# A change to a kernel

A Trainium2 kernel in Tile. Each change is traced through the code before it is run; then its result is given, and at the end why.

## The inputs

From the reference program:

~~~python
D_MODEL = 1024
BATCH = 1
SEQ = 256
DEPTH = 1
HEAD_DIM = 64
FOX_HEADS = 8
NSA_HEADS = 8
NSA_KV_HEADS = 2
CMP_BLOCK = 32
CMP_STRIDE = 16
CMP_HIDDEN = 256
SLC_BLOCK = 64
SLC_TOPK = 16
WINDOW = 512
Q_BLOCK = 128
N_GROUPS = 4
EXPERTS_PER_GROUP = 4
N_EXPERTS = N_GROUPS * EXPERTS_PER_GROUP
TOP_K_IN_GROUP = 2
D_EXPERT = 512
RMS_EPS = 1e-6
NEG_INF = -1e30
FORCE_SCORE = 1e4
FOX_W = FOX_HEADS * HEAD_DIM
NSA_W = NSA_HEADS * HEAD_DIM
NSA_KV_W = NSA_KV_HEADS * HEAD_DIM
IN_COLS = (FOX_W, FOX_W, FOX_W, FOX_HEADS,
           NSA_W, NSA_KV_W, NSA_KV_W, NSA_KV_W, NSA_KV_W, NSA_KV_W, NSA_KV_W, 3 * NSA_HEADS,
           D_MODEL, D_MODEL)
D_IN = sum(IN_COLS)
kernel_name = "hybrid_fox_nsa_hiermoe_block"
_drawn_inputs = setup_inputs
def setup_inputs(seed: int = 0) -> dict:
    key = jax.random.key(seed)
    ks = jax.random.split(key, 26)
    L = DEPTH
    def nrm(k, shape, scale):
        return jax.random.normal(k, shape, jnp.float32) * scale
    def gain(k, shape):
        return 1.0 + 0.02 * jax.random.normal(k, shape, jnp.float32)
    cmp_in = CMP_BLOCK * HEAD_DIM
    return {
        "x": nrm(ks[0], (BATCH, SEQ, D_MODEL), 1.0),
        "norm_mix_g": gain(ks[1], (L, D_MODEL)),
        "w_in": nrm(ks[2], (L, D_MODEL, D_IN), D_MODEL ** -0.5),
        "b_forget": jnp.linspace(1.0, 6.0, FOX_HEADS, dtype=jnp.float32)[None, :] + nrm(ks[3], (L, FOX_HEADS), 0.1),
        "fox_q_g": gain(ks[4], (L, HEAD_DIM)),
        "fox_k_g": gain(ks[5], (L, HEAD_DIM)),
        "nsa_q_g": gain(ks[6], (L, HEAD_DIM)),
        "nsa_k_g": gain(ks[7], (L, HEAD_DIM)),
        "cmp_k_w1": nrm(ks[8], (L, cmp_in, CMP_HIDDEN), cmp_in ** -0.5),
        "cmp_k_w2": nrm(ks[9], (L, CMP_HIDDEN, HEAD_DIM), CMP_HIDDEN ** -0.5),
        "cmp_k_pos": nrm(ks[10], (L, CMP_BLOCK, HEAD_DIM), 0.1),
        "cmp_v_w1": nrm(ks[11], (L, cmp_in, CMP_HIDDEN), cmp_in ** -0.5),
        "cmp_v_w2": nrm(ks[12], (L, CMP_HIDDEN, HEAD_DIM), CMP_HIDDEN ** -0.5),
        "cmp_v_pos": nrm(ks[13], (L, CMP_BLOCK, HEAD_DIM), 0.1),
        "w_fox_up": nrm(ks[14], (L, FOX_W, D_MODEL), FOX_W ** -0.5),
        "w_nsa_up": nrm(ks[15], (L, NSA_W, D_MODEL), NSA_W ** -0.5),
        "w_out": nrm(ks[16], (L, D_MODEL, D_MODEL), D_MODEL ** -0.5),
        "norm_ffn_g": gain(ks[17], (L, D_MODEL)),
        "w_group": nrm(ks[18], (L, D_MODEL, N_GROUPS), D_MODEL ** -0.5),
        "b_group": nrm(ks[19], (L, N_GROUPS), 0.01),
        "w_router": nrm(ks[20], (L, D_MODEL, N_EXPERTS), D_MODEL ** -0.5),
        "b_router": nrm(ks[21], (L, N_EXPERTS), 0.01),
        "w_gate": nrm(ks[22], (L, N_EXPERTS, D_MODEL, D_EXPERT), D_MODEL ** -0.5),
        "w_up": nrm(ks[23], (L, N_EXPERTS, D_MODEL, D_EXPERT), D_MODEL ** -0.5),
        "w_down": nrm(ks[24], (L, N_EXPERTS, D_EXPERT, D_MODEL), D_EXPERT ** -0.5),
    }
def setup_inputs(seed=0):
    import zlib
    import numpy as np
    out = dict(_drawn_inputs(seed))
    spreads = {}
    factors = {'norm_mix_g': 5.052,
     'fox_q_g': 8.0,
     'fox_k_g': 8.0,
     'nsa_q_g': 8.0,
     'nsa_k_g': 8.0,
     'cmp_k_pos': 5.161,
     'b_group': 46.36,
     'b_router': 55.927,
     'cmp_v_pos': 8.0,
     'norm_ffn_g': 8.0}
    for name, (base, spread) in spreads.items():
        noise = np.random.default_rng([zlib.crc32(name.encode()), seed]).standard_normal(out[name].shape)
        drawn = base * np.exp(spread * noise) if base else spread * noise
        out[name] = __import__('jax').numpy.asarray(drawn.astype(out[name].dtype))
    for name, factor in factors.items():
        out[name] = (out[name] * factor).astype(out[name].dtype)
    return out
~~~

## The kernel

This version passes the check below. Parts that the changes do not touch are left out, as marked.

~~~python
from contextlib import ExitStack
import concourse.bass as bass
import concourse.tile as tile
from concourse import mybir
from concourse.masks import make_identity
from concourse._compat import with_exitstack
F32 = mybir.dt.float32
F32R = mybir.dt.float32r
BF16 = mybir.dt.bfloat16
I32 = mybir.dt.int32
AF = mybir.ActivationFunctionType
ALU = mybir.AluOpType
# ... lines 13 to 19 left out
NS = (5, 8, 2, 1, 1, 1)
FINE = 4
LATE = 3, 10, 11
CAP = FULL = 64
C_FQ, C_FK, C_FV, C_FF, C_NQ, C_KC, C_KW, C_GA, C_GB = 0, 512, 1024, 1536, 1544, 2056, 2568, 2848, 3872
@with_exitstack
def block_kernel(ctx, tc, a, out, dbg=None):
    nc = tc.nc
    V, A, G, T = nc.vector, nc.scalar, nc.gpsimd, nc.tensor
    stages = [ctx.enter_context(ExitStack()) for _ in range(7)]
    keep = ctx.enter_context(tc.tile_pool(name="keep", bufs=1))
    ps = ctx.enter_context(tc.tile_pool(name="ps", bufs=1, space=PSUM))
    names = {"o": ["o0"], "tp": ["tp0", "tp1"], "s": ["s0", "s1"], "z": ["z0", "z1", "z2"]}
    mws = [ctx.enter_context(tc.tile_pool(name="mw0", bufs=1, side="right"))]
# ... lines 34 to 39 left out
    at = stages[1].enter_context(tc.tile_pool(name="at", bufs=1, reuse_waits="tile"))
    wk = stages[1].enter_context(tc.tile_pool(name="wk", bufs=2, reuse_waits="tile"))
    def bank(shape, kind, dt=F32):
        tag = names[kind].pop(0)
        names[kind].append(tag)
        return ps.tile(shape, dt, name=tag, tag=tag)
    def bcast(ap, n):
        return bass.AP(tensor=ap.tensor, offset=ap.offset, ap=[[0, 128], [1, n]])
    x_all = keep.tile([128, 2, D], F32, name="x", tag="x")
    x_sb = [x_all[:, t] for t in range(2)]
    gmr = at.tile([16, 128], F32, name="gmr")
    ident = keep.tile([128, 128], F32, name="ident")
    g_row = keep.tile([128, 8], F32, name="g_row")
    dist = at.tile([128, 256], F32, name="dist")
    w_in = a["w_in"][0].rearrange("(k p) n -> p k n", p=128)
    gT = keep.tile([128, 16], F32, name="gT")
    g_mix, g_ffn = gT[:, 0:8], gT[:, 8:16]
    tiles = {}
    nslot = [0]
    slots_ = []
    rest = []
    first = []
    def add_slots(pool, n):
        for _ in range(n):
            slots_.append((pool, f"m{len(slots_)}"))
    def load_expert(i):
        pr, m, c, e = i // 12, i // 4 % 3, i // 2 % 2, i % 2
        j, fine = i - sum(l < i for l in LATE), False
        if i in LATE:
            w = (wk, rt, lw)[LATE.index(i)].tile([128, 4, 512], F32, name="wl", tag=("gh", "yy", "wl")[LATE.index(i)])
        else:
            pool, tag = slots_[j % len(slots_)]
            fine = 0 <= j - len(slots_) < FINE
            w = first[j - len(slots_)] if fine else pool.tile([128, 4, 512], F32, name=tag, tag=tag)
            if j < FINE:
                first.append(w)
        src = a[("w_gate", "w_up", "w_down")[m]][0, 2 * pr + e]
        if m < 2:
            src = src.rearrange("(p k) n -> p k n", p=128)[:, c * 4:c * 4 + 4]
        elif pr < 7:
            src = src.rearrange("(p k) n -> p k n", p=128)[:, 2 * c:2 * c + 2]
            w = w.rearrange("p a b -> p (a b)").rearrange("p (k n) -> p k n", k=2)
        else:
            src = src.rearrange("(k p) n -> p k n", p=128)[:, :, c * 512:c * 512 + 512]
        if i >= 90:
            rest.append((w, src))
            parts = () if e == 0 else ((0, 2), (2, 4)) if i < 95 else ((0, 2), (2, 3), (3, 4))
            for k0, k1 in parts:
                for w_, src_ in rest:
                    nc.sync.dma_start(out=w_[:, k0:k1], in_=src_[:, k0:k1])
            if e == 1:
                rest.clear()
        else:
            K = w.shape[1]
            for k0, k1 in ((0, K // 2), (K // 2, K)) if fine else ((0, K),):
                nc.sync.dma_start(out=w[:, k0:k1], in_=src[:, k0:k1])
        tiles.setdefault((2 * pr + e, m), {})[c] = w
# ... lines 97 to 104 left out
    def rms_ops(r):
        v, y, u, v4, v16 = (r[:, i:i + 1] for i in range(5))
        nw = [lambda w=w: V.scalar_tensor_tensor(u, y, w, y, op0=ALU.mult, op1=ALU.mult) for w in (v, v4, v16)]
        ny = lambda: V.scalar_tensor_tensor(y, u, 3.0, y, op0=ALU.subtract, op1=ALU.mult)
# ... lines 109 to 111 left out
    def split(Ht, Lt, src, eng=None):
        A.activation(Ht, src, AF.Copy)
        (eng or V).tensor_tensor(Lt, src, Ht.bitcast(F32), op=ALU.subtract)
    npc = {"wH": 1, "wL": 1, "raw": -1}
# ... lines 116 to 122 left out
    line = []
# ... lines 124 to 129 left out
        for _ in range(n):
            P = next_of("load")
            if P:
                P["raw"] = raw_of()
                nc.sync.dma_start(out=P["raw"], in_=P["ap"])
    def hi():
        P = next_of("hi")
        if P:
            P["H"] = piece_of("wH")
            A.activation(P["H"], P["raw"], AF.Copy)
    def lo(eng=None):
        P = next_of("lo")
        if P:
            P["L"] = piece_of("wL")
            (eng or V).tensor_tensor(P["L"], P["raw"], P["H"].bitcast(F32), op=ALU.subtract)
    def go():
        i = done_["half"]
        done_["half"] += 1
        if i < 2 * len(line):
            P = line[i // 2]
            P["mm"](i % 2, P)
    def row_chunk(ap, K, lH, lL, done):
        p = []
        def mm(k0):
            def f(t, P):
                if k0 == 0:
                    p.append(bank([128, 512], "z"))
                ts = slice(t * 128, t * 128 + 128)
                for k in (k0, k0 + 1):
                    T.matmul(p[t], lH[k // 4][:, k % 4, ts], P["H"][:, k - k0], start=(k == 0), stop=False)
                    T.matmul(p[t], lH[k // 4][:, k % 4, ts], P["L"][:, k - k0], start=False, stop=False)
                    T.matmul(p[t], lL[k // 4][:, k % 4, ts], P["H"][:, k - k0], start=False, stop=(k == K - 1))
                if k0 == K - 2:
                    done(t, p[t])
            return f
        for k0 in range(0, K, 2):
            line.append({"ap": ap[:, k0:k0 + 2], "mm": mm(k0)})
    hH = [pool.tile([128, 4, S], F32R, name="hH", tag="hH") for pool in (act0, act)]
    hL = [pool.tile([128, 4, S], F32R, name="hL", tag="hL") for pool in (act0, act)]
    st = at.tile([128, 2, 5], F32, name="st")
    rstd = at.tile([128, 2], F32, name="rstd")
    nrstd = at.tile([128, 2], F32, name="nrstd")
    spare = [mws[0].tile([128, 2, D], F32, name=f"m{i}", tag=f"m{i}") for i in range(5)]
    cdup = spare[0][:, 1].rearrange("p (t a e d) -> p t a e d", t=2, a=4, e=2)
    kraw = at.tile([128, 2, 2, 2, 64], F32, name="kraw")
    kss = at.tile([128, 2, 2, 2], F32, name="kss")
    v_s = at.tile([128, 2, 128], F32, name="v_s")
    v_w = at.tile([128, 2, 128], F32, name="v_w")
    warmer = keep.tile([128, 256], BF16, name="warmer")
    cold = bank([128, 512], "z")
    with tc.manual_schedule():
        nc.sync.dma_start(out=x_sb[0], in_=a["x"][0, 0:128, :])
        nc.sync.dma_start(out=gmr[0:8], in_=a["norm_mix_g"][0].rearrange("(c p) -> c p", p=128))
        nc.sync.dma_start(out=gmr[8:16], in_=a["norm_ffn_g"][0].rearrange("(c p) -> c p", p=128))
        WA = []
        for k in range(0, 8, 2):
            r = raw_of()
            Ht = piece_of("wH")
            nc.sync.dma_start(out=r, in_=w_in[:, k:k + 2, C_KC:C_KC + 512])
            if k == 0:
                nc.sync.dma_start(out=x_sb[1], in_=a["x"][0, 128:256, :])
            WA.append((Ht, r))
        rawB = []
        for i in range(2):
            r = spare[2 + i].rearrange("p a n -> p (a n)")[:, 0:1152].rearrange("p (k n) -> p k n", k=4)
            for c0, c1, c in ((C_KW, C_KW + 280, 0), (C_FF, C_FF + 8, 280)):
                nc.sync.dma_start(out=r[:, :, c:c + c1 - c0], in_=w_in[:, 4 * i:4 * i + 4, c0:c1])
            rawB.append(r)
        make_identity(nc, ident)
        G.iota(dist, pattern=[[-1, 256]], base=128, channel_multiplier=1, allow_small_or_imprecise_dtypes=True)
        dcmp = at.tile([128, 2, 16], F32, name="dcmp")
        G.iota(dcmp, pattern=[[128, 2], [-16, 16]], base=-31, channel_multiplier=1, allow_small_or_imprecise_dtypes=True)
        selv = at.tile([128, 8], F32, name="selv")
        for i in range(4):
            G.iota(selv[32 * i:32 * i + 32], pattern=[[-3, 8]], base=0, channel_multiplier=1, allow_small_or_imprecise_dtypes=True)
        hm = at.tile([128, 8], F32, name="hm")
        G.iota(hm, pattern=[[-16, 8]], base=0, channel_multiplier=1, allow_small_or_imprecise_dtypes=True)
        slot = keep.tile([128, CAP], F32, name="slot")
        G.iota(slot, pattern=[[1, CAP]], base=-1000, channel_multiplier=0, allow_small_or_imprecise_dtypes=True)
        pmc = at.tile([128, 128], F32, name="pmc")
        G.iota(pmc, pattern=[[1, 128]], base=0, channel_multiplier=-1, allow_small_or_imprecise_dtypes=True)
        small = at.tile([36, 128], F32, name="small")
        for i, nm in enumerate(("fox_q_g", "fox_k_g", "nsa_q_g", "nsa_k_g")):
            nc.sync.dma_start(out=small[32 + i:33 + i], in_=bass.AP(tensor=a[nm].tensor, offset=a[nm].offset, ap=[[64, 1], [0, 2], [1, 64]]))
        for i, nm in enumerate(("cmp_k_pos", "cmp_v_pos")):
            nc.sync.dma_start(out=small[16 * i:16 * i + 16], in_=a[nm][0].rearrange("(j e) d -> j (e d)", e=2))
        bfo = at.tile([128, 8], F32, name="bfo")
        nc.sync.dma_start(out=bfo, in_=bcast(a["b_forget"], 8))
        w2 = at.tile([128, 2, 2, 64], F32, name="w2")
        for i, nm in enumerate(("cmp_k_w2", "cmp_v_w2")):
            nc.sync.dma_start(out=w2[:, i], in_=a[nm][0].rearrange("(c p) d -> p c d", p=128))
        wr = keep.tile([128, 8, 20], F32, name="wr")
        nc.sync.dma_start(out=wr[:, :, 0:4], in_=a["w_group"][0].rearrange("(k p) n -> p k n", p=128))
        nc.sync.dma_start(out=wr[:, :, 4:20], in_=a["w_router"][0].rearrange("(k p) n -> p k n", p=128))
        nc.sync.dma_start(out=g_row, in_=a["norm_ffn_g"][0].rearrange("(p k) -> p k", k=8))
        brt = keep.tile([128, 20], F32, name="brt")
        nc.sync.dma_start(out=brt[:, 0:4], in_=bcast(a["b_group"], 4))
        nc.sync.dma_start(out=brt[:, 4:20], in_=bcast(a["b_router"], 16))
        V.memset(warmer, 1.0)
        V.memset(st, 0.0)
        A.activation(nrstd, st[:, 0, 0:2], AF.Exp)
        def heat(n):
            for i in range(n):
                T.matmul(cold[:, 0:256], warmer[:, 0:128], warmer, start=True, stop=True, skip_group_check=True)
        heat(16)
        p = bank([128, 512], "o")
        T.transpose(p[:, :16], gmr, ident[:16, :16])
        A.activation(gT, p[:, :16], AF.Copy)
        hp = {}
        def flip(k):
            hp[k] = bank([128, 256], ("tp", "s")[k % 2])
# ... lines 241 to 243 left out
        def norm(src, k, ts):
            A.activation(hH[k // 4][:, k % 4, ts], src, AF.Copy, scale=g_mix[:, k:k + 1])
            V.scalar_tensor_tensor(hL[k // 4][:, k % 4, ts], src, g_mix[:, k:k + 1], hH[k // 4][:, k % 4, ts].bitcast(F32), op0=ALU.mult, op1=ALU.subtract)
# ... lines 247 to 254 left out
        def flip1(t):
            h = [bank([128, 128], ("tp", "s")[k]) for k in range(2)]
# ... lines 257 to 279 left out
        for k in range(2, 8, 2):
# ... lines 281 to 285 left out
            LA.append(piece_of("wL"))
# ... lines 287 to 304 left out
        for t in range(2):
            p, rs1 = pA[t], rstd[:, t:t + 1]
            A.activation(cdup[:, t], p[:, 0:256].rearrange("p (a d) -> p a d", a=4)[:, :, None, :].to_broadcast([128, 4, 2, 64]), AF.Copy, scale=rs1)
            A.activation(kraw[:, 0, t], p[:, 256:384].rearrange("p (g d) -> p g d", g=2), AF.Copy, scale=rs1)
            A.activation(v_s[:, t], p[:, 384:512], AF.Copy, scale=rs1)
    identb = keep.tile([128, 128], BF16, name="identb")
    V.tensor_copy(identb, ident)
    cmask = at.tile([128, 256], F32, name="cmask")
    V.tensor_scalar(cmask, dist, 0.0, BIG, op0=ALU.is_lt, op1=ALU.mult)
# ... lines 314 to 323 left out
    V.tensor_scalar(mcmp, dcmp, 0.0, BIG, op0=ALU.is_lt, op1=ALU.mult)
# ... lines 325 to 330 left out
    V.tensor_scalar(selt, selv, 2.5, None, op0=ALU.is_lt)
# ... lines 332 to 338 left out
    V.tensor_scalar(hmt, hm, 15.5, None, op0=ALU.is_lt)
    V.tensor_scalar(hm, hm, -0.5, None, op0=ALU.is_gt)
    V.tensor_tensor(hm, hm, hmt, op=ALU.mult)
    if FULL < CAP:
        V.memset(slot[:, FULL:], -1.0)
    before = keep.tile([128, 128], BF16, name="before")
    V.tensor_scalar(before, pmc, 0.0, None, op0=ALU.is_gt)
    V.scalar_tensor_tensor(before, identb, -1000.0, before, op0=ALU.mult, op1=ALU.add)
    oneb = warmer[:, 0:128]
    half = keep.tile([128, 2, 3], F32, name="half")
# ... lines 349 to 352 left out
    p = bank([128, 512], "tp")
# ... lines 354 to 361 left out
    V.tensor_scalar(hrstd, rstd, 0.5, None, op0=ALU.mult)
# ... lines 363 to 373 left out
    order = [i for i in range(96) if i not in LATE]
# ... lines 375 to 380 left out
    def qk_heads(qT, gain):
# ... lines 382 to 394 left out
        def turned(t):
            p = bank([128, 4, 128], "tp")
            for j in range(4):
                T.transpose(p[:, j], st_["raw"][t][:, 2 * j:2 * j + 2].rearrange("p a d -> p (a d)"), ident)
            A.activation(qT[:, :, t * 128:t * 128 + 128], p, AF.Copy, scale=gain)
        def done(t, p):
# ... lines 401 to 403 left out
            A.activation(st_["raw"][t], p.rearrange("p (h d) -> p h d", h=8), AF.Copy, scale=rstd[:, t:t + 1])
            if t == 0:
                bg.append(lambda: squares(0))
# ... lines 407 to 416 left out
    def fv_done(t, p):
        A.activation(v_f[:, t], p, AF.Copy, scale=rstd[:, t:t + 1])
# ... lines 419 to 427 left out
    def mix_turn(hf, t):
        p = bank([128, 4, 128], "tp")
# ... lines 430 to 433 left out
    def nsa_unit(pr, b):
# ... lines 435 to 440 left out
        return dict(scores=scores, more=[[alibi[:, 2 * pr + i, 128:256], alibi[:, 2 * pr + i]] for i in range(2)],
                    gate=ng[:, :, 2 * pr:2 * pr + 2, 1 + b].rearrange("p t h -> p h t"),
                    vs=[[vb[:, k, g * 64:g * 64 + 64] for k in range(2)]] * 2, first=b == 0, cmp=pr if b else None, out=oB if b else None, pr=pr)
    def fox_unit(pr):
# ... lines 445 to 453 left out
        return dict(scores=scores, more=[[cmask[:, 128:256], cmask]] * 2, gate=None,
                    vs=[[v_f[:, k, (2 * pr + i) * 64:(2 * pr + i) * 64 + 64] for k in range(2)] for i in range(2)], first=True, cmp=None, out=oA, pr=pr)
# ... lines 456 to 471 left out
    def u_norm(u):
        V.reciprocal(u["sm"], u["sm"])
        if u["gate"] is not None:
# ... lines 475 to 479 left out
    def u_turn(u):
        u["PT"] = []
        for i in range(2):
            p = bank([128, 384], "tp")
# ... lines 484 to 486 left out
            A.activation(PT, p, AF.Copy)
            u["PT"].append(PT)
    def u_av(u):
        if u["first"]:
            obank[0] = bank([128, 256], "o")
        o, last = obank[0], u["out"] is not None
        u["o"] = o
        for k, c, cs in ((0, slice(0, 256), slice(0, 256)), (1, slice(256, 384), slice(128, 256))):
            for i in (1, 0):
                T.matmul(o[64 * i:64 * i + 64, cs], u["vs"][i][k], u["PT"][i][:, c], start=(u["first"] and k == 0),
                         stop=(last and k == 1 and u["cmp"] is None), tile_position=(0, 64 * i), skip_group_check=True)
    def u_out(u):
        if u["out"] is None:
            return
        o = u["o"]
        if u["cmp"] is not None:
            T.matmul(o, vblk[:, 2 * u["pr"]:2 * u["pr"] + 2].rearrange("p a d -> p (a d)"), pcT, start=False, stop=True, skip_group_check=True)
        u["ob"] = wk.tile([128, S], F32, name="ob")
        A.activation(u["ob"], o, AF.Copy)
    def u_parts(u):
        if u["out"] is not None:
            split(u["out"][0][:, u["pr"]], u["out"][1][:, u["pr"]], u["ob"])
    for c0, done in ((C_NQ, qk_heads(nqT, gq_nsa)), (C_FQ, qk_heads(fqT, gq_fox)), (C_GA, gate_done(0, 0)), (C_FK, qk_heads(fkT, gk_fox)),
                     (C_FV, fv_done), (C_GA + 512, gate_done(0, 1)), (C_GB, gate_done(1, 0)), (C_GB + 512, gate_done(1, 1))):
        row_chunk(w_in[:, :, c0:c0 + 512], 8, hH, hL, done)
# ... lines 512 to 517 left out
    for i, c in ((0, 0), (1, 0), (0, 1), (1, 1), (2, 0), (3, 0), (2, 1), (3, 1)):
        WO[i, c] = {"ap": wo[:, 2 * i:2 * i + 2, 512 * c:512 * c + 512]}
        line.append(WO[i, c])
    w1 = [a[nm][0].rearrange("(h j p) f -> p j h f", p=128, h=2) for nm in ("cmp_k_w1", "cmp_v_w1")]
    w1t = {}
    def load_w1(j):
        w1t[j] = []
        for kv in range(2):
# ... lines 526 to 528 left out
            w1t[j].append(r)
    with tc.manual_schedule():
# ... lines 531 to 536 left out
        def splitB(i):
            Ht, Lt = piece_of("wH"), piece_of("wL")
            split(Ht[:, :, :288], Lt[:, :, :288], rawB[i // 2][:, i % 2 * 2:i % 2 * 2 + 2])
            WB.append((Ht, Lt))
# ... lines 541 to 555 left out
        def cdup_turn(i):
            p = bank([128, 2, 256], "tp")
# ... lines 558 to 569 left out
        def mlp(j):
            for jj in range(2):
                for kv in (1, 0):
                    for hf in range(2):
                        o = 64 * hf + 32 * kv
                        T.matmul(ph[o:o + 32, 0:256], blkT[:, kv, hf * 8 + j + jj].rearrange("p g n -> p (g n)"), w1t[j][kv][:, hf, jj],
                                 start=(j + jj == 0), stop=(j + jj == 7), tile_position=(0, o), skip_group_check=True)
# ... lines 577 to 584 left out
        for i in range(2):
            A.activation(cT[:, 2 * i:2 * i + 2], pc[i], AF.Copy)
# ... lines 587 to 591 left out
        for t in range(2):
            p, rs1 = pB[t], rstd[:, t:t + 1]
            A.activation(kraw[:, 1, t], p[:, 0:128].rearrange("p (g d) -> p g d", g=2), AF.Copy, scale=rs1)
            A.activation(v_w[:, t], p[:, 128:256], AF.Copy, scale=rs1)
# ... lines 596 to 605 left out
        def kk_turn(b):
            p = bank([128, 2, 2, 128], "tp")
# ... lines 608 to 610 left out
            A.activation(kSW[:, b], p.rearrange("p g t k -> p g (t k)"), AF.Copy, scale=gk_nsa)
# ... lines 612 to 656 left out
        A.activation(hb, ph[64:128, 0:256], AF.Copy)
# ... lines 658 to 669 left out
        A.activation(ge, ge, AF.Tanh, scale=0.7978845608028654)
# ... lines 671 to 674 left out
        def g_turn():
            p = bank([128, 512], "tp")
# ... lines 677 to 680 left out
        def c_in():
            p = bank([128, 512], "tp")
# ... lines 683 to 687 left out
            A.activation(kcr, p[0:32, 0:64], AF.Copy)
# ... lines 689 to 707 left out
        def c_turn():
            p = bank([128, 512], "tp")
            T.transpose(p[:, 0:32], kcn.rearrange("p a d -> p (a d)"), ident[:32, :32])
            V.tensor_scalar(kcT, p[:, 0:32], gk_nsa, None, op0=ALU.mult)
        def c_scores():
            p = bank([128, 2, 256], "tp")
            for qd in range(2):
                for i in (1, 0, 3, 2):
                    h = 4 * qd + i
                    r = slice(64 * (h % 2), 64 * (h % 2) + 64)
                    T.matmul(p[32 * i:32 * i + 32, qd], kcT[r], nqT[r, h // 2], start=True, stop=True, tile_position=(64 * (h % 2), 32 * i))
            A.activation(scT, p, AF.Copy)
        def c_bias():
            p = bank([128, 2, 2, 4, 2, 16], "tp")
# ... lines 722 to 726 left out
        def c_exp():
            V.tensor_reduce(mc, scf, axis=AX.X, op=ALU.min)
            V.tensor_tensor(scf, scf, mc[:, :, None].to_broadcast([128, 16, 16]), op=ALU.subtract)
# ... lines 730 to 737 left out
        def c_out():
            p = bank([128, 2, 128], "tp")
# ... lines 740 to 742 left out
        def f_log():
            V.scalar_tensor_tensor(fu, fu, -1.0, fe, op0=ALU.add, op1=ALU.subtract)
            V.tensor_tensor(fu, fl, fu, op=ALU.subtract)
            V.scalar_tensor_tensor(fl, ff2, 0.0, fu, op0=ALU.min, op1=ALU.subtract)
        def f_sum():
            p = bank([128, 512], "tp")
# ... lines 749 to 753 left out
            for i in range(3):
# ... lines 755 to 757 left out
                if i < 2:
                    V.tensor_tensor(cum, cum, dk, op=ALU.subtract)
            V.tensor_copy(cpart[:, :, 1], cpart[:, :, 0])
        def f_turn():
            pb = bank([128, 2, 128], "tp", BF16)
# ... lines 763 to 768 left out
        add_slots(mws[0], NS[0])
        units = [nsa_unit(pr, b) for pr in range(4) for b in range(2)] + [fox_unit(pr) for pr in range(4)]
        for n in range(len(units) + 1):
# ... lines 772 to 776 left out
            if w and w["cmp"] is not None:
# ... lines 778 to 788 left out
            if w and w["cmp"] is not None:
# ... lines 790 to 798 left out
            if v and v["cmp"] is None:
# ... lines 800 to 804 left out
            if 3 <= n < 3 + NS[0]:
                load_expert(order[EARLY])
# ... lines 807 to 815 left out
        mws.append(ctx.enter_context(tc.tile_pool(name="mw1", bufs=1, side="right", reuse_waits="tile")))
        add_slots(mws[1], NS[1])
        mixH = [pool.tile([128, 4, S], F32R, name="mixH", tag="hH") for pool in (act0, act)]
        mixL = [pool.tile([128, 4, S], F32R, name="mixL", tag="hL") for pool in (act0, act)]
        for i in range(8):
# ... lines 821 to 827 left out
            if i < NS[1]:
                load_expert(order[EARLY])
# ... lines 830 to 836 left out
    mws.append(ctx.enter_context(tc.tile_pool(name="mw2", bufs=1, side="right", reuse_waits="tile")))
    add_slots(mws[2], NS[2])
# ... lines 839 to 875 left out
    def flip4(t, c):
        p = bank([128, 4, 128], "tp")
# ... lines 878 to 880 left out
    def flip2(i):
        p = bank([128, 2, 128], "tp")
        for j in range(2):
            T.transpose(p[:, j], xm[1][:, (2 * i + j) * 128:(2 * i + j) * 128 + 128], ident)
        A.activation(xT[1][:, 2 * i:2 * i + 2], p, AF.Copy)
    def logits(t, k0, k1):
        for k in range(k0, k1):
# ... lines 888 to 892 left out
    def xparts(i, c0, c1):
        A.activation(by_row(xH[i], c0, c1), eights(xm[i], c0, c1), AF.Copy)
    def xrest(i, c0, c1):
        V.tensor_tensor(by_row(xL[i], c0, c1), eights(xm[i], c0, c1), by_row(xH[i], c0, c1).bitcast(F32), op=ALU.subtract)
    def square(t, c0, c1, i):
        A.activation(junk[:, c0 % 512:c0 % 512 + c1 - c0], xm[t][:, c0:c1], AF.Square, accum_out=ssq[:, t, i:i + 1])
    py = [bank([128, 512], "s") for t in range(2)]
# ... lines 900 to 905 left out
    def more_slots(i, *ended):
        for j in ended:
            stages[j].close()
        mws.append(ctx.enter_context(tc.tile_pool(name=f"mw{i}", bufs=1, side="right", reuse_waits="tile")))
        add_slots(mws[i], NS[i])
    def mm(i, c, t, c0=0, c1=512):
# ... lines 912 to 944 left out
    A.activation(xT[0][:, 0:4], p, AF.Copy)
    p = flip4(1, 0)
    A.activation(xT[1][:, 0:4], p, AF.Copy)
# ... lines 948 to 955 left out
    square(0, 512, 1024, 1)
    for t in range(2):
        V.tensor_scalar(rs[:, t, 5:6], ssq[:, t, 0:1], 1.0 / D, EPS, op0=ALU.mult, op1=ALU.add)
    mm(2, 1, 1, 0, 256)
    mm(3, 1, 1, 0, 256)
    p = flip4(0, 1)
    mm(2, 1, 1, 256, 512)
    A.activation(xT[0][:, 4:8], p, AF.Copy)
    logits(0, 4, 8)
    mm(3, 1, 1, 256, 512)
    evac(1, 512, 768)
    square(1, 512, 768, 1)
    flip2(2)
    xparts(0, 512, 1024)
    xrest(0, 512, 1024)
    V.scalar_tensor_tensor(rs[:, 0, 0:1], ssq[:, 0, 1:2], 1.0 / D, rs[:, 0, 5:6], op0=ALU.mult, op1=ALU.add)
    for i in range(EARLY, sum(NS)):
        load_expert(order[i])
    load_expert(LATE[2])
    with tc.manual_schedule():
        def root_ops(t, i):
            v, y, u, q = (rs[:, t, j:j + 1] for j in range(4))
            return [lambda: A.activation(q, ssq[:, t, i:i + 1], AF.Sqrt, scale=1.0 / D, bias=rs[:, t, 5:6]),
                    lambda: V.reciprocal(y, q),
                    lambda: V.scalar_tensor_tensor(u, y, v, y, op0=ALU.mult, op1=ALU.mult),
                    lambda: V.scalar_tensor_tensor(y, u, 3.0, y, op0=ALU.subtract, op1=ALU.mult)]
        n0, n1, r0, r1 = root_ops(0, 1), root_ops(1, 2), route_ops(0), route_ops(1)
        def run(*fs):
            for f in fs:
                f()
        run(*n0, *r0[:3])
        evac(1, 768, 1024)
        square(1, 768, 1024, 2)
        V.scalar_tensor_tensor(rs[:, 1, 5:6], ssq[:, 1, 1:2], 1.0 / D, rs[:, 1, 5:6], op0=ALU.mult, op1=ALU.add)
        n1[0]()
        run(r0[3])
        warm = bank([128, 512], "z")
        def keep_warm(n):
            for i in range(n):
                T.matmul(warm[:, 0:256], identb, warmer, start=True, stop=True, skip_group_check=True)
        logits(1, 0, 2)
        flip2(3)
        logits(1, 2, 6)
        run(r0[4])
        V.scalar_tensor_tensor(rs[:, 1, 0:1], ssq[:, 1, 2:3], 1.0 / D, rs[:, 1, 5:6], op0=ALU.mult, op1=ALU.add)
        run(r0[5], n1[1], r0[6], n1[2], r0[7], n1[3])
        stages[0].close()
        act = ctx.enter_context(tc.tile_pool(name="act2", bufs=1, reuse_waits="tile"))
        wk = ctx.enter_context(tc.tile_pool(name="wk2", bufs=1, reuse_waits="tile"))
        for i in LATE[:2]:
            load_expert(i)
        slots_.append((keep, "x"))
        xH.append(act.tile([128, D], F32R, name="xH1"))
        xL.append(act.tile([128, D], F32R, name="xL1"))
        xparts(1, 0, 1024)
        load_expert(order[sum(NS)])
        logits(1, 6, 8)
        T.matmul(ros[0][:, 20:36], before, Cb[:, 0], start=True, stop=True)
        keep_warm(8)
        Sr = wk.tile([128, 2, 4 * CAP], F32R, name="one4")
        r1[0]()
        onehot(Sr, 0, 0, 4)
        run(*r1[1:])
        for c in (0, 512):
            xrest(1, c, c + 512)
        xg = wk.tile([128, 8, 256], F32, name="xg")
        parts = [((0,), "s"), ((1,), "tp"), ((2, 3), "tp"), ((4, 5), "z"), ((6, 7), "z")]
        gp = [bank([128, len(ks), 256], nm) for ks, nm in parts]
        def gmm(i, t):
            ks = parts[i][0]
            for j, k in enumerate(ks):
                cs = slice(k * 128, k * 128 + 128)
                T.matmul(gp[i][:, j], xH[t][:, cs], Sr[:, t], start=(t == 0 and j == 0), stop=False, skip_group_check=True)
                T.matmul(gp[i][:, j], xL[t][:, cs], Sr[:, t], start=False, stop=(t == 1), skip_group_check=True)
        def rank1():
            T.matmul(ros[1][:, 20:36], oneb, Cb[:, 0], start=True, stop=False)
            T.matmul(ros[1][:, 20:36], before, Cb[:, 1], start=False, stop=True)
        for i in range(3):
            gmm(i, 0)
        rank1()
        gmm(3, 0)
        onehot(Sr, 1, 0, 4)
        gmm(4, 0)
        pg0 = bank([128, 512], "z")
        def gate0(k):
            for i in range(2):
                T.matmul(pg0[64 * i:64 * i + 64], xg[:, k, 64 * i:64 * i + 64], tiles[i, 0][k // 4][:, k % 4], start=(k == 0), stop=(k == 7),
                         tile_position=(0, 64 * i))
        for i, (ks, _) in enumerate(parts):
            gmm(i, 1)
            for j, k in enumerate(ks):
                if i % 2 == 0:
                    V.tensor_scalar(xg[:, k], gp[i][:, j], g_row[:, k:k + 1], None, op0=ALU.mult)
                else:
                    A.activation(xg[:, k], gp[i][:, j], AF.Copy, scale=g_row[:, k:k + 1])
            if i == 2:
                for k in range(4):
                    gate0(k)
        rank_, lg_, rstd2 = small_([128, 2, 16], "rank_"), small_([128, 2, 20], "lg_"), small_([128, 2], "rstd2")
        for t in range(2):
            V.tensor_copy(rank_[:, t], rank[t])
        V.tensor_copy(lg_, lg)
        V.tensor_scalar(rstd2, rs[:, :, 1], -0.5, None, op0=ALU.mult)
        rank, lg = [rank_[:, t] for t in range(2)], lg_
        for k in range(4, 8):
            gate0(k)
    gl, el = lg[:, :, 0:4], lg[:, :, 4:20].rearrange("p t (g e) -> p t g e", g=4)
    gm = small_([128, 2], "gm")
    V.tensor_reduce(gm, gl, axis=AX.X, op=ALU.max)
    pc_ = bank([128, 16], "tp")
    for t in range(2):
        T.matmul(pc_, oneb, Cb[:, t], start=(t == 0), stop=(t == 1))
    most = small_([128, 1], "most")
    V.tensor_reduce(most, pc_, axis=AX.X, op=ALU.max)
    mosti = small_([128, 1], "mosti", I32)
    V.tensor_copy(mosti, most)
    ge_ = small_(B4, "ge_")
    V.tensor_tensor(ge_, gl, gm[:, :, None].to_broadcast(B4), op=ALU.subtract)
    A.activation(ge_, ge_, AF.Exp)
    esel = small_(B5, "esel")
    V.tensor_tensor(esel, el, ohg[:, :, :, None].to_broadcast(B5), op=ALU.mult)
    ein = small_(B4, "ein")
    V.tensor_reduce(ein, esel.rearrange("p t g e -> p t e g"), axis=AX.X, op=ALU.add)
    em = small_([128, 2], "em")
    V.tensor_reduce(em, ein, axis=AX.X, op=ALU.max)
    V.tensor_tensor(ein, ein, em[:, :, None].to_broadcast(B4), op=ALU.subtract)
    A.activation(ein, ein, AF.Exp)
    stab = small_([128, 1], "stab")
    A.activation(stab, ein[:, 1, 0:1], AF.Silu)
    cw = small_([128, 2, 17], "cw")
    cw5 = cw[:, :, 0:16].rearrange("p t (g e) -> p t g e", g=4)
    V.tensor_tensor(cw5, Cm, ein[:, :, None, :].to_broadcast(B5), op=ALU.mult)
    ws = small_([128, 2], "ws")
    gs = small_([128, 2], "gs")
    V.tensor_reduce(ws, cw[:, :, 0:16], axis=AX.X, op=ALU.add)
    V.tensor_reduce(gs, ge_, axis=AX.X, op=ALU.add)
    V.tensor_tensor(ws, ws, gs, op=ALU.mult)
    V.reciprocal(ws, ws)
    V.tensor_tensor(cw[:, :, 0:16], cw[:, :, 0:16], ws[:, :, None].to_broadcast([128, 2, 16]), op=ALU.mult)
    V.tensor_copy(cw[:, :, 16], rstd2)
    cres = small_([128, 2, 17], "cres")
    V.tensor_copy(cres, cw)
    cb3 = small_([128, 2, 17, 3], "cb3", BF16)
    for i in range(3):
        V.tensor_copy(cb3[:, :, :, i], cres)
        if i < 2:
            V.tensor_tensor(cres, cres, cb3[:, :, :, i], op=ALU.subtract)
    nxt = [sum(NS) + 1]
    acc = [bank([128, 512], nm) for nm in ("o", "s", "s", "z")]
    names["z"].pop()
    acc = [acc[0:2], acc[2:4]]
    def gather(q):
        xg = wk.tile([128, 8, 256], F32, name="xg")
        Sr = (wk, wk1[0])[q % 2].tile([128, 2, 4 * CAP], F32R, name="one4")
        for t in range(2):
            onehot(Sr, t, 4 * q, 4)
        for k in range(0, 8, 2):
            p = bank([128, 2, 256], "tp")
            for j in range(2):
                cs = slice((k + j) * 128, (k + j) * 128 + 128)
                for i, (X, t) in enumerate(((xH, 0), (xL, 0), (xH, 1), (xL, 1))):
                    T.matmul(p[:, j], X[t][:, cs], Sr[:, t], start=(i == 0), stop=(i == 3))
            V.tensor_tensor(xg[:, k:k + 2], p, g_row[:, k:k + 2, None].to_broadcast([128, 2, 256]), op=ALU.mult)
        return xg
    def slots(pr, Sb):
        p = bank([128, 9], "tp")
        for i, cc in enumerate((2 * pr, 2 * pr + 1, 16)):
            for t in range(2):
                T.matmul(p[:, 3 * i:3 * i + 3], Sb[:, t], cb3[:, t, cc], start=(t == 0), stop=(t == 1))
        c = wk.tile([128, 3], F32, name="csl", bufs=2)
        j6 = wk.tile([128, 6], F32, name="j6", bufs=2)
        V.tensor_tensor_reduce(j6, p[:, 0:6], half.rearrange("p a b -> p (a b)"), 1.0, 0.0, ALU.mult, ALU.add, c[:, 0:1])
        V.tensor_reduce(c[:, 1:2], p[:, 6:9], axis=AX.X, op=ALU.add)
        V.tensor_tensor(c[:, 2:3], c[:, 0:1], c[:, 1:2], op=ALU.mult)
        return c
    def rows(Sb):
        pt = bank([128, 2, 128], "tp", BF16)
        for t in range(2):
            T.transpose(pt[:, t], Sb[:, t], identb)
        ST = wk1[0].tile([128, 2, 128], F32R, name="ST", bufs=3)
        V.tensor_copy(ST, pt)
        return ST
    def proj(w0, w1, xg, o, between=(), after=()):
        p = bank([128, 512], "z")
        for k in range(8):
            for i, w in enumerate((w0, w1)):
                T.matmul(p[64 * i:64 * i + 64], xg[:, k, o + 64 * i:o + 64 * i + 64], w[k // 4][:, k % 4], start=(k == 0), stop=(k == 7),
                         tile_position=(0, 64 * i))
            if k == 3:
                for f in between:
                    f()
            if k == 5:
                for f in after:
                    f()
        return p
    def scatter(yHL, ST, c0, n, first=False, stop=False):
        for t in range(2):
            q = acc[t][c0 // 512][:, c0 % 512:c0 % 512 + n]
            T.matmul(q, ST[:, t], yHL[:, 0, c0:c0 + n], start=first, stop=False, skip_group_check=True)
            T.matmul(q, ST[:, t], yHL[:, 1, c0:c0 + n], start=False, stop=stop, skip_group_check=True)
    def parts(yHL, p, c0, n):
        A.activation(yHL[:, 0, c0:c0 + n], p[:, 0:n], AF.Copy)
        V.tensor_tensor(yHL[:, 1, c0:c0 + n], p[:, 0:n], yHL[:, 0, c0:c0 + n].bitcast(F32), op=ALU.subtract)
    xgs, wk1 = {0: xg}, []
    gh = wk.tile([128, 4, 512], F32, name="gh", tag="gh")
    sg, hid, hdT = gh[:, 0], gh[:, 1], gh[:, 2].rearrange("p (f c) -> p f c", f=4)
    def down(pr, f, p, c0, n=512, both=(0, 1)):
        for i in both:
            w = tiles[2 * pr + i, 2]
            w = w[f // 2][:, f % 2, c0:c0 + n] if pr < 7 else w[c0 // 512][:, f, c0 % 512:c0 % 512 + n]
            T.matmul(p[64 * i:64 * i + 64, 0:n], hdT[:, f, 64 * i:64 * i + 64], w,
                     start=(f == 0), stop=(f == 3), tile_position=(0, 64 * i))
    def ready(pr):
        Sb = wk.tile([128, 2, 2 * CAP], BF16, name="one2")
        for t in range(2):
            onehot(Sb, t, 2 * pr, 2)
        def rest_():
            c = slots(pr, Sb)
            return c, Sb, rows(Sb) if pr else None
        return rest_
    def silu(pg, c):
        A.activation(sg, pg, AF.Silu, scale=c[:, 1:2])
    pg0, later = [pg0], []
    def expert_pair(pr, pend):
        xg, o = xgs[pr // 2], pr % 2 * 128
        if pr == 1:
            pu = proj(tiles[2, 1], tiles[3, 1], xg, o, pre0, [lambda: (pre.append(ready(1)()), silu(pg0[1], pre[0][0])),
                                                               lambda: later.append(ready(2))])
            c, Sb, ST = pre.pop(0)
        elif pr:
            pg = proj(tiles[2 * pr, 0], tiles[2 * pr + 1, 0], xg, o)
            c, Sb, ST = pre.pop()
            silu(pg, c)
            pu = proj(tiles[2 * pr, 1], tiles[2 * pr + 1, 1], xg, o, [lambda: pre.append(ready(pr + 1)())])
        else:
            pu = proj(tiles[0, 1], tiles[1, 1], xg, o, [lambda: pre.append(ready(0)())])
            c, Sb, ST = pre.pop()
            silu(pg0[0], c)
        fours = lambda h: h.rearrange("p (q k) -> p k q", k=4)
        V.scalar_tensor_tensor(hid.rearrange("p (k q) -> p k q", k=4), fours(sg), c[:, 2:3], fours(pu), op0=ALU.mult, op1=ALU.mult)
        if pr == 1:
            pend = pend[0], pend[1][0]
        if pend:
            scatter(*pend, 0, 512, pr == 1)
        if pend and pr % 2 == 1:
            scatter(*pend, 512, 512, pr == 1)
        def turn():
            p = bank([128, 4, 128], "tp")
            for f in range(4):
                T.transpose(p[:, f], hid[:, f * 128:f * 128 + 128], ident)
            A.activation(hdT, p, AF.Copy)
        if pr == 0:
            pg0.append(proj(tiles[2, 0], tiles[3, 0], xg, 128, [turn]))
        else:
            turn()
        if pend and pr % 2 == 0:
            scatter(*pend, 512, 512)
        if pr % 2 == 1:
            xgs[pr // 2 + 1] = gather(pr // 2 + 1)
        if later:
            pre.append(later.pop()())
        y = rt.tile([128, 2, D], F32R, name="y", tag="yy")
        for c0 in (0, 512):
            pd = bank([128, 512], "tp")
            for f in range(4):
                down(pr, f, pd, c0)
            parts(y, pd, c0, 512)
        for i in range(12):
            if nxt[0] < 96 - len(LATE):
                load_expert(order[nxt[0]])
                nxt[0] += 1
        if pr in (2, 4):
            for t in (pr // 4,):
                for hf in range(2):
                    for X in (xH, xL):
                        o = acc[t][hf].rearrange("p (q k) -> p k q", k=8)
                        V.tensor_tensor(o, o, by_row(X[t], hf * 512, hf * 512 + 512).bitcast(F32), op=ALU.add)
        if pr == 0:
            lw_.close()
            wk1.append(ctx.enter_context(tc.tile_pool(name="wk3", bufs=1, side="right", reuse_waits="tile")))
            got = []
            pre0.append(lambda: got.append(rows(Sb)))
            return y, got
        return y, ST
    def last_pair(pend):
        xg, o = xgs[3], 128
        c, Sb, ST = pre.pop()
        pg = proj(tiles[14, 0], tiles[15, 0], xg, o, [lambda c0=c0: scatter(*pend, c0, 512) for c0 in (0, 512)])
        A.activation(sg, pg, AF.Silu, scale=c[:, 1:2])
        pu = [bank([128, 512], nm) for nm in ("z", "tp")]
        def up(k0, k1, h):
            for k in range(k0, k1):
                for i in range(2):
                    T.matmul(pu[h][64 * i:64 * i + 64, 0:256], xg[:, k, o + 64 * i:o + 64 * i + 64],
                             tiles[14 + i, 1][k // 4][:, k % 4, 256 * h:256 * h + 256], start=(k == 0), stop=(k == 7), tile_position=(0, 64 * i))
        for k in range(0, 4):
            up(k, k + 1, 0)
            up(k, k + 1, 1)
        for k in (4, 6):
            up(k, k + 2, 0)
            up(k, k + 2, 1)
        for h in range(2):
            hc = slice(256 * h, 256 * h + 256)
            V.scalar_tensor_tensor(hid[:, hc], sg[:, hc], c[:, 2:3], pu[h][:, 0:256], op0=ALU.mult, op1=ALU.mult)
        p = bank([128, 4, 128], "tp")
        for h in range(2):
            for f in (2 * h, 2 * h + 1):
                T.transpose(p[:, f], hid[:, f * 128:f * 128 + 128], ident)
            A.activation(hdT[:, 2 * h:2 * h + 2], p[:, 2 * h:2 * h + 2], AF.Copy)
        y = rt.tile([128, 2, D], F32R, name="y", tag="yy")
        pd = {c0: bank([128, 512], nm) for c0, nm in ((0, "z"), (512, "z"), (768, "tp"))}
        def leave(t, c0, n, more=None, eng=None):
            o, dst = acc[t][c0 // 512][:, c0 % 512:c0 % 512 + n], res[:, t, c0:c0 + n]
            if more is not None:
                V.tensor_tensor(dst, more, dst, op=ALU.add)
            elif t == 0 or c0:
                A.activation(dst, o, AF.Copy)
            else:
                V.tensor_copy(dst, o)
            (eng or nc.sync).dma_start(out=out[0, t * 128:(t + 1) * 128, c0:c0 + n], in_=dst)
        for f in range(4):
            down(7, f, pd[0], 0)
        parts(y, pd[0], 0, 512)
        for t in range(2):
            A.activation(res[:, t, 768:1024], acc[t][1][:, 256:512], AF.Copy)
        down(7, 0, pd[512], 512, 256, (0,))
        down(7, 0, pd[768], 768, 256, (0,))
# ... lines 1283 to 1285 left out
        down(7, 0, pd[512], 512, 256, (1,))
        down(7, 0, pd[768], 768, 256, (1,))
        for f in range(1, 4):
            for c0 in (512, 768):
                down(7, f, pd[c0], c0, 256)
        parts(y, pd[512], 512, 256)
        scatter(y, ST, 512, 256, stop=True)
        parts(y, pd[768], 768, 256)
        more = [bank([128, 512], nm) for nm in ("z", "tp")]
# ... lines 1295 to 1304 left out
        for pr in range(7):
            pend = expert_pair(pr, pend)
    pool, tag = slots_[nxt[0] % len(slots_)]
# ... lines 1308 to 1311 left out
    with tc.If(n_most > FULL):
        xg = wk.tile([128, 8, 256], F32, name="xg")
        for t in range(2):
            xo = rt.tile([128, D], F32, name="sqx", tag="yy")
            V.tensor_tensor(xo, xH[t].bitcast(F32), xL[t].bitcast(F32), op=ALU.add)
            for k in range(8):
                p = bank([128, 128], "tp")
# ... lines 1319 to 1325 left out
        with tc.For_i(0, 16, 1) as e:
            ws3 = []
            for m, nm in enumerate(("w_gate", "w_up", "w_down")):
                src = a[nm][0][bass.ds(e, 1)].rearrange("o (p k) n -> p (o k) n" if m < 2 else "o (k p) n -> p (o k) n", p=128)
                hs_ = []
                for c in range(2):
                    pool, tag = slots_[2 * m + c]
                    w = pool.tile([128, 4, 512], F32, name=tag, tag=tag)
                    nc.sync.dma_start(out=w, in_=src[:, c * 4:c * 4 + 4] if m < 2 else src[:, :, c * 512:c * 512 + 512])
                    hs_.append(w)
                ws3.append(hs_)
            ce = wk.tile([128, 2], F32, name="ce")
            V.tensor_copy(ce, cof[:, bass.ds(e * 2, 2)])
            for t in range(2):
# ... lines 1340 to 1346 left out
                p = bank([128, 4, 128], "tp")
                for f in range(4):
                    T.transpose(p[:, f], hid[:, f * 128:f * 128 + 128], ident)
                A.activation(hdT, p, AF.Copy)
                for hf in range(2):
                    cs = slice(hf * 512, hf * 512 + 512)
                    p = bank([128, 512], "tp")
                    for f in range(4):
                        T.matmul(p, hdT[:, f], ws3[2][hf][:, f], start=(f == 0), stop=(f == 3))
# ... lines 1356 to 1358 left out
_INS = ["x", "norm_mix_g", "w_in", "b_forget", "fox_q_g", "fox_k_g", "nsa_q_g", "nsa_k_g", "cmp_k_w1", "cmp_k_w2", "cmp_k_pos",
        "cmp_v_w1", "cmp_v_w2", "cmp_v_pos", "w_fox_up", "w_nsa_up", "w_out", "norm_ffn_g", "w_group", "b_group", "w_router",
# ... lines 1361 to 1376 left out
~~~

## The check

Each version is built for the chip and then run in the instruction-level simulator with its race detector on. The run must end, and the outputs must be finite and agree with the reference within bounds. A version can fail by a data race, a semaphore race, a deadlock, NaN or inf, wrong values, a read of memory that it has not written, or a refusal by the build. The simulator fills memory that was never written with NaN and refuses most reads of bytes that still belong to an earlier tile. Tile gives a tile its slot at its first write; tiles of one tag take their slots in the order in which the code first writes them, while other ready work may be reordered; a deadlock over slots is found when the kernel is built.

## Change 1, to the kernel above

~~~diff
--- before.py
+++ after.py
@@ -1004,11 +1004,9 @@
         wk = ctx.enter_context(tc.tile_pool(name="wk2", bufs=1, reuse_waits="tile"))
         for i in LATE[:2]:
             load_expert(i)
-        slots_.append((keep, "x"))
         xH.append(act.tile([128, D], F32R, name="xH1"))
         xL.append(act.tile([128, D], F32R, name="xL1"))
         xparts(1, 0, 1024)
-        load_expert(order[sum(NS)])
         logits(1, 6, 8)
         T.matmul(ros[0][:, 20:36], before, Cb[:, 0], start=True, stop=True)
         keep_warm(8)
@@ -1100,7 +1098,7 @@
         V.tensor_copy(cb3[:, :, :, i], cres)
         if i < 2:
             V.tensor_tensor(cres, cres, cb3[:, :, :, i], op=ALU.subtract)
-    nxt = [sum(NS) + 1]
+    nxt = [sum(NS)]
     acc = [bank([128, 512], nm) for nm in ("o", "s", "s", "z")]
     names["z"].pop()
     acc = [acc[0:2], acc[2:4]]
@@ -1159,12 +1157,27 @@
     xgs, wk1 = {0: xg}, []
     gh = wk.tile([128, 4, 512], F32, name="gh", tag="gh")
     sg, hid, hdT = gh[:, 0], gh[:, 1], gh[:, 2].rearrange("p (f c) -> p f c", f=4)
-    def down(pr, f, p, c0, n=512, both=(0, 1)):
+    hdH = gh[:, 2, 0:256].bitcast(F32R).rearrange("p (f c) -> p f c", f=2)
+    hdL = gh[:, 3, 0:256].bitcast(F32R).rearrange("p (f c) -> p f c", f=2)
+    room = keep.tile([128, 4, 512], F32R, name="room", tag="x")
+    wH = {}
+    def down(pr, f, p, c0, n=512, both=(0, 1), first=None, last=None):
         for i in both:
             w = tiles[2 * pr + i, 2]
             w = w[f // 2][:, f % 2, c0:c0 + n] if pr < 7 else w[c0 // 512][:, f, c0 % 512:c0 % 512 + n]
             T.matmul(p[64 * i:64 * i + 64, 0:n], hdT[:, f, 64 * i:64 * i + 64], w,
-                     start=(f == 0), stop=(f == 3), tile_position=(0, 64 * i))
+                     start=(f == 0) if first is None else first, stop=(f == 3) if last is None else last, tile_position=(0, 64 * i))
+    def two(pr, f, c0):
+        for i in range(2):
+            w, H = tiles[2 * pr + i, 2][0][:, f, c0:c0 + 512], room[:, 2 * f + i]
+            A.activation(H, w, AF.Copy)
+            V.tensor_tensor(w.bitcast(F32R), w, H.bitcast(F32), op=ALU.subtract)
+            wH[f, i] = H, w.bitcast(F32R)
+    def down3(f, p, first=False, last=False):
+        for j, (h, w) in enumerate(((hdH, 0), (hdH, 1), (hdL, 0))):
+            for i in range(2):
+                T.matmul(p[64 * i:64 * i + 64], h[:, f, 64 * i:64 * i + 64], wH[f, i][w], start=(first and j == 0),
+                         stop=(last and j == 2), tile_position=(0, 64 * i))
     def ready(pr):
         Sb = wk.tile([128, 2, 2 * CAP], BF16, name="one2")
         for t in range(2):
@@ -1191,6 +1204,8 @@
             pu = proj(tiles[0, 1], tiles[1, 1], xg, o, [lambda: pre.append(ready(0)())])
             c, Sb, ST = pre.pop()
             silu(pg0[0], c)
+        two(pr, 0, 0)
+        two(pr, 1, 0)
         fours = lambda h: h.rearrange("p (q k) -> p k q", k=4)
         V.scalar_tensor_tensor(hid.rearrange("p (k q) -> p k q", k=4), fours(sg), c[:, 2:3], fours(pu), op0=ALU.mult, op1=ALU.mult)
         if pr == 1:
@@ -1203,7 +1218,9 @@
             p = bank([128, 4, 128], "tp")
             for f in range(4):
                 T.transpose(p[:, f], hid[:, f * 128:f * 128 + 128], ident)
-            A.activation(hdT, p, AF.Copy)
+            A.activation(hdH, p[:, 0:2], AF.Copy)
+            V.tensor_tensor(hdL, p[:, 0:2], hdH.bitcast(F32), op=ALU.subtract)
+            A.activation(hdT[:, 2:4], p[:, 2:4], AF.Copy)
         if pr == 0:
             pg0.append(proj(tiles[2, 0], tiles[3, 0], xg, 128, [turn]))
         else:
@@ -1215,11 +1232,20 @@
         if later:
             pre.append(later.pop()())
         y = rt.tile([128, 2, D], F32R, name="y", tag="yy")
-        for c0 in (0, 512):
-            pd = bank([128, 512], "tp")
-            for f in range(4):
-                down(pr, f, pd, c0)
-            parts(y, pd, c0, 512)
+        pd = bank([128, 512], "tp")
+        down3(0, pd, first=True)
+        down3(1, pd)
+        two(pr, 0, 512)
+        two(pr, 1, 512)
+        down(pr, 2, pd, 0, first=False)
+        down(pr, 3, pd, 0)
+        parts(y, pd, 0, 512)
+        pd = bank([128, 512], "tp")
+        down(pr, 2, pd, 512, first=True)
+        down(pr, 3, pd, 512, last=False)
+        down3(0, pd)
+        down3(1, pd, last=True)
+        parts(y, pd, 512, 512)
         for i in range(12):
             if nxt[0] < 96 - len(LATE):
                 load_expert(order[nxt[0]])
~~~

### Trace

1. Hunks in order.
- Hunk 1 removes `slots_.append((keep, "x"))` and `load_expert(order[sum(NS)])`. `slots_` stays at 5+8+2+1+1+1 = 18 entries instead of 19.
- Hunk 2 starts `nxt` at 18 instead of 19.
- Hunk 3 adds F32R views `hdH` (gh row 2, columns 0:256) and `hdL` (gh row 3, columns 0:256), a tile `room` on keep tag `x`, new flags on `down`, and helpers `two` and `down3`.
- Hunk 4 calls `two` for column half 0 before `hid`.
- Hunk 5 writes `hdH`, `hdL` and `hdT[:, 2:4]` in `turn`.
- Hunk 6 rewrites the down projection in two `tp` banks.

2. Slot rotation. Is any load now waiting for data behind it on the sync queue? The initial loads cover j = 0..17 plus the three LATE tiles, so i = 0..20. Pair 0 reads i = 0..11 and the gate of pair 1, i = 12..15; all are present. After pair 0, j = 18..29 reuse the slots of j = 0..11 (i up to 14), all read already. After pair 1, j = 30..41 reuse j = 12..23. Pair 2 needs j up to 32, which waits on j = 14 (i = 17, pair 1). In general pair p needs j up to 12p+8, which waits on j = 12p-10, a tile of pair p-1. No cycle here.

3. The `fine` test: j = 18..21 give `j - len(slots_)` = 0..3, so `first[0..3]` are used. i = 21 has m = 2, and the rearranged view has K = 2, so the halves are (0,1) and (1,2). Legal.

4. The tail of the loads: after pair 5 `nxt` is 90, and after pair 6 it is 93. i = 92 (j = 89) only appends to `rest`; i = 93 (j = 90), one pair later, issues both. Both writes come before the reads by the last pair. This holds.

5. `pool, tag = slots_[nxt[0] % len(slots_)]`: 93 % 19 was 17; 93 % 18 is now 3, hence (mw0, "m3"). What lives there? The four lines after it are left out, but a new tile of that tag is the evident use, and `res` has no other printed definition. The fallback loop takes `slots_[2 * m + c]`, entries 0..5, which include 3 and did not include 17. If the tile is `res` and the left-out lines 1356 to 1358 accumulate into it, m3 in the loop waits for a tile still to be used in that loop: a slot cycle with bufs=1. The deciding lines are not printed, so this remains a serious possibility, not a certainty.

6. `room`: [128, 4, 512] F32R is 8 KiB, the same as `x_all`, so tag `x` does not grow. The first write is in pair 0, and Tile makes it wait for the accessors of x. Indices `2 * f + i` run 0..3. The second `two` (half 512) is traced after `down3(1, pd)`, so its overwrite follows the reads of half 0. Closed by `down3(1, pd)` standing before `two(pr, 0, 512)`.

7. `two` in place: w is `tiles[2 * pr + i, 2][0][:, f, c0:c0 + 512]`, and for pr < 7 that tile is [128, 2, 1024]; f = 0, 1 fit. A reads w into H; V reads w and H and writes w's own bytes. One-to-one overlap on a two-input op; SBUF operands all start at partition 0, so no quadrant mismatch. The c = 0 tiles of pair 0 are i = 8, 9, loaded up front. The value is w - H, the wanted remainder.

8. `turn`: `hdH` fills columns 0:256 of gh row 2, `hdT[:, 2:4]` fills 256:512. Row 3 has no other printed use in pairs 0..6. `hdL` has one PSUM input and one SBUF input, which VectorE allows. `last_pair` writes all four f of `hdT` before reading them.

9. Accumulation flags, first bank: `down3(0, first=True)` starts on j = 0 for each i; i = 0 and 1 write partitions 0:64 and 64:128, different quadrants. `down(…, 2, first=False)` has stop False; `down(…, 3)` has start False and stop True. Second bank: f = 2 starts for both i, f = 3 has `last=False`, `down3(1, last=True)` stops. The product hdH·wH + hdH·wL + hdL·wH is the usual split. Values are sound.

10. y in pair 0 shares tag `yy` with i = 10 (f = 2, 3). `parts(y, pd, 0, 512)` waits for the half-512 reads of that tile. Those go to another `tp` bank and need only `hdT`; the later `down3` needs `two(512)`, issued on A and V before `parts`. No cycle.

11. Operands of `down3`: lhsT is `h[:, f, 64 * i:64 * i + 64]` in F32R, rhs is `wH[f, i][w]` in F32R, the output is `p[64 * i:64 * i + 64]`, with `tile_position=(0, 64 * i)`. Is a float32r matmul allowed in a 64-column tile at column 64? The printed F32R matmuls (`row_chunk`, `gmm`, `gather`, `scatter`) all write 128 partitions with no `tile_position`. Every column-tiled one whose dtypes are printed (`proj`, `gate0`, the old `down`, `up`) takes F32 operands. The Trainium skill's PSUM page states that float32r matmuls force col_grp to 0xf, all four column strips. A column tile at 64 needs col_grp restricted to the upper two strips, which contradicts the forced mask. The first such instruction is `down3(0, pd, first=True)` in pair 0, i = 1 (i = 0 also asks for half the columns).

12. The skill does not print a refusal message for that combination, so the finding rests on the forced mask and on the mode needing column strips. If the builder checks it, the refusal comes while the instruction is created, before any scheduling.

13. Weighing. The F32R column tile is on every path and met at build in pair 0. The m3 collision of step 5 would be met later in the same build, at scheduling, as a slot deadlock, and depends on unseen lines. Data order, values and uninitialised reads close. The forecast is a refusal by the build over the float32r matmul in a column tile, with deadlock next.

Verdict before the run: the build refuses it (chance of passing: 16 in 100).

### Result

The version deadlocked.

~~~text
DeadlockException: Deadlock detected!
Tile m3_4077 (needed by I-4078, InstDMACopy from kernel.py::1360) is waiting for a slot of tag 'm3' (without tag= or offset=, a tile's tag is its name) of pool 'mw0' (bufs=1); all of that tag's slots are held by res_3858.
Tile z2_4124 (needed by I-4133, InstMatmult from kernel.py::1370) is waiting for a slot of tag 'z2' (without tag= or offset=, a tile's tag is its name) of pool 'ps' (bufs=1); all of that tag's slots are held by z2_4086.
If the tiles on a line above must be live at the same time, raise bufs= for their tag or give some of them another tag.
  line 1399, in kernel: with tile.TileContext(nc) as tc:
~~~

## Trying a fix

Step 5 found it: `93 % 18` gives m3, so `res_3858` holds the only buffer that fallback load `m3_4077` wants; the z2 line likely follows. Removing slot 19 set it off. `res` needs a buffer outside entries 0..5; tag "x" is equally large and free after pair 6.

~~~diff
--- before.py
+++ after.py
@@ -1331,5 +1331,5 @@
         for pr in range(7):
             pend = expert_pair(pr, pend)
-    pool, tag = slots_[nxt[0] % len(slots_)]
+    pool, tag = keep, "x"
     res = pool.tile([128, 2, D], F32, name="res", tag=tag)
     with tc.manual_schedule():
~~~

The fallback loop takes only entries 0..5 of `slots_`, so nothing there competes with a `res` on tag `x`. Its predecessor `room` is last read by `down3` in pair 6, before `last_pair` writes `res`, and 8 KiB fits, if `res` likely has that size. The risk is a second fault behind the first: the float32r column tiles that the trace doubted, or a value or race error that only the run shows. That leaves passing likely. Chance of passing: 80 in 100.

The patched version was refused by the build.

~~~text
DOES NOT COMPILE: [INTERNAL_ERROR] [NCC_INLA001] Unhandled exception with message: === BIR verification failed ===
Reason: Instruction output is consumed by FP32r matmult I-2740 but is not rounded to FP32r
Instruction: I-2703
Opcode: Activation
Instruction Source: (Activation: I-2703)Source Kernel "kernel:"File "kernel.py",line 1190
Output index: 0
Argument AP:
Access Pattern: [[2048,128],[1,512]]
Offset: 0
Memory Location: {gh_2667}@SB<0,35552>(128x8192)#Internal DebugInfo: <gh_2667||[128, 4, 512]>
[cut]
~~~

### A second try, on top of the first

The slot deadlock is gone; a build refusal that it hid now shows. I-2703 writes 512 columns of `gh_2667` at offset 0, which is `sg`, as plain F32. FP32r matmul I-2740 reads `hdH` or `hdL` from other columns of that tile, so the test evidently goes by memory location. `hdH = gh[:, 2, 0:256].bitcast(F32R)` set it off. `w.bitcast(F32R)` repeats the slip on weight tiles filled by DMA. Give each FP32r operand of `down3` a tile written only as F32R. `room` is one, and its 8 KiB suffice if one expert's weight pair is held at a time. Zero columns beside the halves give full 128-column matmuls, as in `gather`, which also removes the column tile doubted in step 11.

~~~diff
--- before.py
+++ after.py
@@ -1158,8 +1158,9 @@
     gh = wk.tile([128, 4, 512], F32, name="gh", tag="gh")
     sg, hid, hdT = gh[:, 0], gh[:, 1], gh[:, 2].rearrange("p (f c) -> p f c", f=4)
-    hdH = gh[:, 2, 0:256].bitcast(F32R).rearrange("p (f c) -> p f c", f=2)
-    hdL = gh[:, 3, 0:256].bitcast(F32R).rearrange("p (f c) -> p f c", f=2)
     room = keep.tile([128, 4, 512], F32R, name="room", tag="x")
-    wH = {}
+    hdP = room[:, 2:4, 0:384].rearrange("p a (f s) -> p a f s", f=2)
+    for i in range(2):
+        for f in range(2):
+            V.tensor_scalar(hdP[:, i, f, 64:128], ident[:, 0:64], 0.0, None, op0=ALU.mult)
     def down(pr, f, p, c0, n=512, both=(0, 1), first=None, last=None):
         for i in both:
@@ -1168,15 +1169,12 @@
             T.matmul(p[64 * i:64 * i + 64, 0:n], hdT[:, f, 64 * i:64 * i + 64], w,
                      start=(f == 0) if first is None else first, stop=(f == 3) if last is None else last, tile_position=(0, 64 * i))
-    def two(pr, f, c0):
+    def down3(pr, f, p, c0):
         for i in range(2):
-            w, H = tiles[2 * pr + i, 2][0][:, f, c0:c0 + 512], room[:, 2 * f + i]
-            A.activation(H, w, AF.Copy)
-            V.tensor_tensor(w.bitcast(F32R), w, H.bitcast(F32), op=ALU.subtract)
-            wH[f, i] = H, w.bitcast(F32R)
-    def down3(f, p, first=False, last=False):
-        for j, (h, w) in enumerate(((hdH, 0), (hdH, 1), (hdL, 0))):
-            for i in range(2):
-                T.matmul(p[64 * i:64 * i + 64], h[:, f, 64 * i:64 * i + 64], wH[f, i][w], start=(first and j == 0),
-                         stop=(last and j == 2), tile_position=(0, 64 * i))
+            w = tiles[2 * pr + i, 2][0][:, f, c0:c0 + 512]
+            A.activation(room[:, 0], w, AF.Copy)
+            V.tensor_tensor(room[:, 1], w, room[:, 0].bitcast(F32), op=ALU.subtract)
+            for j, (h, v) in enumerate(((0, 0), (0, 1), (1, 0))):
+                T.matmul(p, hdP[:, h, f, 64 * i:64 * i + 128], room[:, v], start=(f == 0 and i == 0 and j == 0),
+                         stop=(f == 1 and i == 1 and j == 2))
     def ready(pr):
         Sb = wk.tile([128, 2, 2 * CAP], BF16, name="one2")
@@ -1205,6 +1203,4 @@
             c, Sb, ST = pre.pop()
             silu(pg0[0], c)
-        two(pr, 0, 0)
-        two(pr, 1, 0)
         fours = lambda h: h.rearrange("p (q k) -> p k q", k=4)
         V.scalar_tensor_tensor(hid.rearrange("p (k q) -> p k q", k=4), fours(sg), c[:, 2:3], fours(pu), op0=ALU.mult, op1=ALU.mult)
@@ -1219,6 +1215,8 @@
             for f in range(4):
                 T.transpose(p[:, f], hid[:, f * 128:f * 128 + 128], ident)
-            A.activation(hdH, p[:, 0:2], AF.Copy)
-            V.tensor_tensor(hdL, p[:, 0:2], hdH.bitcast(F32), op=ALU.subtract)
+            for i in range(2):
+                h, l = (hdP[:, v, :, 128 * i:128 * i + 64] for v in range(2))
+                A.activation(h, p[:, 0:2, 64 * i:64 * i + 64], AF.Copy)
+                V.tensor_tensor(l, p[:, 0:2, 64 * i:64 * i + 64], h.bitcast(F32), op=ALU.subtract)
             A.activation(hdT[:, 2:4], p[:, 2:4], AF.Copy)
         if pr == 0:
@@ -1233,18 +1231,12 @@
             pre.append(later.pop()())
         y = rt.tile([128, 2, D], F32R, name="y", tag="yy")
-        pd = bank([128, 512], "tp")
-        down3(0, pd, first=True)
-        down3(1, pd)
-        two(pr, 0, 512)
-        two(pr, 1, 512)
-        down(pr, 2, pd, 0, first=False)
-        down(pr, 3, pd, 0)
-        parts(y, pd, 0, 512)
-        pd = bank([128, 512], "tp")
-        down(pr, 2, pd, 512, first=True)
-        down(pr, 3, pd, 512, last=False)
-        down3(0, pd)
-        down3(1, pd, last=True)
-        parts(y, pd, 512, 512)
+        pd = [bank([128, 512], "tp") for _ in range(2)]
+        for h in range(2):
+            down3(pr, 0, pd[h], 512 * h)
+            for f in (2, 3):
+                down(pr, f, pd[h], 512 * h, first=False, last=False)
+            down3(pr, 1, pd[h], 512 * h)
+        for h in range(2):
+            parts(y, pd[h], 512 * h, 512)
         for i in range(12):
             if nxt[0] < 96 - len(LATE):
~~~

Every new FP32r operand now lies in `room`, whose writers all output F32R, so `gh` and the weight tiles stay plain F32. Weights fill rows 0 and 1, the padded halves 384 columns of rows 2 and 3; nothing grows. Both `tp` banks are filled before `parts` first writes `y`, so pair 0's `yy` tile is read out first. The risk is the group check over mixed 128- and 64-partition matmuls, or a further build rule; passing is somewhat likelier than not. Chance of passing: 66 in 100.

The patched version passed the check.

The run confirms both repairs in the simulator, not on a chip. The patch cures both faults for the check; the F32 remainder in the weight tiles was never tested alone, nor was a column tile refused. It gives up the early weight split before `hid`, room for both `f` at once, and the 64-column tiles of `down3`. That the message's matmul reads `hdH` or `hdL` is inference. The first try's diff prints the definition of `res`, but the lines that still use `res` in or after the loop are left out, so that part rests on the deadlock message.

## Why change 1 failed

A tag with `bufs=1` gives its slot to one live tile; the deadlock message shows the rule. Before the change the index after pair 6 was 17, outside the six entries that the fallback takes; the change made it 3, inside them. Nothing printed states that it must stay outside them.

The second rule comes from the build's refusal: the output of an activation that counts as consumed by a float32r matmul must be rounded to FP32r. The refused write lay in another row of the tile than the float32r views, so disjoint columns of one tile were no protection; a `bitcast` view rounds nothing else in it. The kernel's own float32r operands, such as `Sr`, `ST` and `xH`, are tiles declared F32R.

On a chip. The build stops while the instructions are being ordered, so no program exists and nothing reaches a chip.

The trace in hindsight. Step 11 went too far, and with it the forecast of step 13. From the skill's remark that float32r matmuls force col_grp to 0xf the trace inferred a refusal of `down3`; step 12 granted that the finding rested on that mask. That remark concerns which `has_written` bits are cleared: the silicon followed the written quadrants in spite of the mask. The build traced past `down3` to the fallback, so no refusal came at instruction creation. The later refusal was about rounding, and the patched version has no float32r column tile, so the runs leave that question open.

Step 5 had the first fault, with the right arithmetic, and step 13 ranked it second. It also named `res` as the likely tile. That changed index was firmer evidence than an inferred operand rule.

The second fault was missed. Step 8 checked the columns of `gh` for overlap, but not that `sg` is written as plain F32 in the tile whose views feed the float32r matmuls. Step 7 did not ask this of the weight tiles either, and step 11 took the F32R type of the views as enough.

To carry over. When a change alters the length of a rotating slot list, recompute every later `index % len(list)` and compare the chosen tag with the tags that later code takes by fixed index while that tile may still be live. Give float32r operands tiles that are written as F32R throughout; an F32R view is not enough where an activation, as here, writes the same tile as plain F32. A hardware note on a mask is not a build refusal unless it says so.
